# A change to a kernel

A Trainium2 kernel in Tile. Each change is traced through the code before it is run; then its result is given, and at the end why.

## The inputs

From the reference program:

~~~python
D_MODEL = 1024
BATCH = 1
SEQ = 2048
DEPTH = 2
N_A_LAYERS = DEPTH // 2
N_B_LAYERS = DEPTH - N_A_LAYERS
SSM_EXPAND = 2
D_INNER = SSM_EXPAND * D_MODEL
SSM_HEAD_DIM = 64
SSM_HEADS = D_INNER // SSM_HEAD_DIM
SSM_GROUPS = 4
SSM_STATE = 128
CONV_WIDTH = 4
CHUNK = 256
CONV_DIM = D_INNER + 2 * SSM_GROUPS * SSM_STATE
SSM_IN_DIM = D_INNER + CONV_DIM + SSM_HEADS
MLA_HEADS = 16
QK_NOPE = 64
QK_ROPE = 32
V_HEAD = 64
Q_LORA = 384
KV_LORA = 256
ROPE_BASE = 10000.0
Q_BLOCK = 128
MLA_IN_DIM = Q_LORA + MLA_HEADS * V_HEAD
EPS = 1e-6
kernel_name = "yoco_mamba2_mla_hybrid"
~~~

The reference program's inputs, by name, type and shape:

~~~text
x: float32 [1, 2048, 1024]
positions: int32 [1, 2048]
g_pre: float32 [2, 1024]
ssm_w_in: float32 [1, 1024, 5152]
ssm_conv_w: float32 [1, 4, 3072]
ssm_conv_b: float32 [1, 3072]
ssm_dt_bias: float32 [1, 32]
ssm_A_log: float32 [1, 32]
ssm_D: float32 [1, 32]
ssm_g_out: float32 [1, 2048]
ssm_w_out: float32 [1, 2048, 1024]
kv_g_in: float32 [1024]
kv_w_down: float32 [1024, 288]
kv_g_latent: float32 [256]
kv_w_up: float32 [256, 2048]
mla_w_in: float32 [1, 1024, 1408]
mla_g_q: float32 [1, 384]
mla_w_uq: float32 [1, 384, 1536]
mla_w_out: float32 [1, 1024, 1024]
g_final: float32 [1024]
~~~

## The kernel

This version passes the check below. Parts that the changes do not touch are left out, as marked.

~~~python
import heapq
from collections import deque
from contextlib import ExitStack
import numpy as np
import concourse.bass as bass
import concourse.tile as tile
from concourse import mybir
from concourse._compat import with_exitstack
F32 = mybir.dt.float32
F32R = mybir.dt.float32r
BF16 = mybir.dt.bfloat16
F16 = mybir.dt.float16
# ... lines 13 to 18 left out
P = 128
T = 2048
D = 1024
DI = 2048
G = 4
H = 32
NH = 16
EPS = 1e-6
TB = 512
NB = T // TB
KD = D // P
# ... lines 30 to 34 left out
SZ = 4
EV0 = ['big', 'Xp', 'big', 'Sp', 'wsp']
EV1 = ['big', 'yT', 'Xp', 'big', 'Sp']
# ... lines 38 to 44 left out
RANKS = {
# ... lines 46 to 54 left out
    "E": "4820 7032 5941 11903 -484 5049 -1687 -1139 6364 6439 10885 -3760 3896 2631 1947 -2878 "
# ... lines 56 to 79 left out
    "D": "17214 3965 5505 -3742 ",
# ... lines 81 to 96 left out
PACKED = (("ident", P), ("triu", P), ("mask", P), ("g0", KD), ("go", 16), ("cw", 96), ("cb", 24),
          ("g1", KD), ("gk", KD), ("gkl", 2), ("gqs", 3), ("inv", 1),
          ("dtb", H), ("ea", H), ("Dsk", H))
PACK = sum(n for _, n in PACKED)
C1, C2, C3 = 6.28125, 1.93500518798828125e-3, 3.01991598196e-7
class Pace:
# ... lines 103 to 107 left out
        self.slot, self.order, self.coming, self.sums = {}, [], [], []
# ... lines 109 to 133 left out
    def issue(self, e, task, busy, delay=0.0, after=None):
# ... lines 135 to 137 left out
        if after:
            self.at(self.until[e] + delay, after, *task[1:])
# ... lines 140 to 143 left out
    def run(self):
        while True:
# ... lines 146 to 153 left out
            while self.coming and self.coming[0][0] <= self.now:
                _, _, f, args = heapq.heappop(self.coming)
# ... lines 156 to 158 left out
    def fits(self, task):
        kind, n, *at = task
        if kind == "E":
# ... lines 162 to 178 left out
    def tensor(self):
        if self.sums and self.spare["ps"]:
            return self.do_Y(self.sums.pop())
# ... lines 182 to 192 left out
    def do_S(self, n, j, c):
# ... lines 194 to 196 left out
        if j == c == 0:
            self.ready["SP"].append(("D", n))
        self.issue("PE", ("S", n, j, c), 3 * (w / 2.4 + 2.5) + 60 * (c == qb), 200,
                   lambda *t: self.ready["DVE"].append(("M", *t)))
    def do_D(self, n):
        self.issue("SP", ("D", n), (1200, 1200, 1800, 600)[self.jobs[n][1]])
# ... lines 203 to 208 left out
    def do_N(self, n, j):
        qb = self.jobs[n][1]
        self.issue("DVE", ("N", n, j), 250 if qb else 70, 120,
                   lambda n, j: self.ready["ACT"].extend(("E", n, j, c) for c in range(qb + 1)))
    def do_E(self, n, j, c):
        self.take("Pr", n, j, c)
        self.issue("ACT", ("E", n, j, c), 245 + self.width(n, j, c) * 0.832, 175, self.scored_out)
# ... lines 216 to 221 left out
        at = n if n >= 4 * NH - 4 else n // 4 * 4 + 3
# ... lines 223 to 326 left out
class Net:
# ... lines 328 to 331 left out
    def name(self, s):
        self.n += 1
        return f"{s}_{self.n}"
    def t(self, pool, tag, shape, dt=F32, bufs=None):
        return pool.tile(shape, dt, name=self.name(tag), tag=tag, bufs=bufs)
# ... lines 337 to 359 left out
    def split(self, hi, lo, src, scale=None):
        nc = self.nc
        if scale is None:
            nc.scalar.activation(hi, src, AF.Copy)
            nc.vector.tensor_tensor(lo, src, hi.bitcast(F32), ALU.subtract)
        else:
            nc.scalar.activation(hi, src, AF.Copy, scale=scale)
            nc.vector.scalar_tensor_tensor(lo, src, scale, hi.bitcast(F32), ALU.mult, ALU.subtract)
    def pair16(self, hi, lo, src, scale=1.0):
        self.nc.scalar.activation(hi, src, AF.Copy, scale=scale)
        self.nc.vector.scalar_tensor_tensor(lo, src, scale, hi, ALU.mult, ALU.subtract)
    def wunit(self, src, n, scale=None, norm=None):
        with self.tc.high_priority(AHEAD):
# ... lines 373 to 376 left out
            if norm is not None:
                self.nc.scalar.activation(w[1][:, :n], raw[:, :n], AF.Square,
                                          scale=1.0 if scale is None else scale, accum_out=norm)
            self.split(w[0][:, :n], w[1][:, :n], raw[:, :n], scale)
# ... lines 381 to 441 left out
    def dt_norm(self):
        nc, v = self.nc, self.nc.vector
        raw = self.t(self.wp, "wraw", [P, TB], bufs=WRAW)
        self.load_dt(raw)
        q = self.t(self.sp, "cacc", [P, TB], bufs=2)
        v.tensor_tensor(q[:, :KD * H], raw[:, :KD * H], raw[:, :KD * H], ALU.mult)
        v.tensor_reduce(self.nrm[:, :, 3 * G:3 * G + 1], q[:, :KD * H].rearrange("p (k c) -> p k c", k=KD),
                        AX.X, ALU.add)
    def load_dt(self, raw):
        self.nc.sync.dma_start(raw[:, :KD * H].rearrange("p (k c) -> p k c", k=KD),
# ... lines 452 to 495 left out
    def keep2(self, ks):
        nc, v, a = self.nc, self.nc.vector, self.a
        held = []
        for k in ks:
            rows = slice(k * P, (k + 1) * P)
            A, B = (self.t(self.hh, "hx", [P, D], bufs=4) for _ in range(2))
# ... lines 502 to 507 left out
            junk = self.t(self.wp, "wraw", [P, D], BF16, bufs=WRAW)
            for i, (x, g) in enumerate(((A, g1), (B[:, 0:384], g1), (B[:, 384:672], gk))):
                nc.scalar.activation(junk[:, :x.shape[1]], x, AF.Square, scale=g, accum_out=n[:, i:i + 1])
            f = self.row_power(n, 3, self.e2[:, k:k + 1], (g1, gk))
            wide = junk[:, 512:768].rearrange("p (j h i) -> p j h i", j=2, h=8)
            for j in range(2):
                x = junk[:, 256 + 16 * j:272 + 16 * j]
                v.tensor_copy(wide[:, j], x.unsqueeze(1).to_broadcast([P, 8, 16]))
            yield
            self.col_norms(junk[:, 512:768], 2, self.nkr, k == 0)
            for x, g, at in ((B[:, 384:672], 2, KV2), (B[:, 0:384], 1, CQ2),
# ... lines 519 to 523 left out
                if len(held) > 1:
                    nc.sync.dma_start(*held.pop(0))
                yield
        nc.sync.dma_start(*held.pop(0))
# ... lines 528 to 556 left out
    def channel_powers(self):
# ... lines 558 to 567 left out
        v.tensor_copy(row, r.unsqueeze(1).to_broadcast([1, 8, 16]))
# ... lines 569 to 589 left out
    def keep_up(self):
        nc, v, a = self.nc, self.nc.vector, self.a
        held = []
        for k in range(5):
            key = k < 2
            src, r0, gain, n0 = (a["kv_w_up"], k, self.gkl, 0) if key else (a["mla_w_uq"], k - 2, self.gqs, 4)
            rows, g = slice(r0 * P, (r0 + 1) * P), gain[:, r0:r0 + 1]
            A = self.t(self.hh, "hx", [P, D], bufs=4)
            nc.sync.dma_start(A, src[rows, 0:D])
            parts = [A]
            if not key:
                B = self.t(self.hh, "hx", [P, D], bufs=4)
                nc.sync.dma_start(B[:, 0:TB], src[rows, D:D + TB])
# ... lines 603 to 605 left out
            squares = [self.t(self.wp, "wraw", [P, D], BF16, bufs=WRAW)[:, :x.shape[1]] for x in parts]
            for i, x in enumerate(parts):
                nc.scalar.activation(squares[i], x, AF.Square, scale=g, accum_out=n[:, i:i + 1])
# ... lines 609 to 613 left out
            for i in range(2 if key else 3):
# ... lines 615 to 617 left out
                if len(held) > 1:
                    nc.sync.dma_start(*held.pop(0))
                yield
        nc.sync.dma_start(*held.pop(0))
# ... lines 622 to 627 left out
    def beside(parts, more):
        for main in parts:
            for _ in main:
                next(more, None)
                yield
        for _ in more:
            pass
    def w2(self, at, n, k, late=False):
# ... lines 636 to 648 left out
    def dt_pair(self, b):
        nc = self.nc
        w = self.t(self.wp, "wraw", [P, KD, 2, H], F16, bufs=WRAW)
        if b == 1:
            raw = self.t(self.wp, "wraw", [P, TB], bufs=WRAW)
            self.load_dt(raw)
            for k in range(KD):
                self.pair16(w[:, k, 0], w[:, k, 1], raw[:, k * H:(k + 1) * H], self.rw[:, k:k + 1])
# ... lines 657 to 660 left out
    def rsqrt(self, pool, ms, n):
# ... lines 662 to 668 left out
        for _ in range(3):
# ... lines 670 to 677 left out
    def rows_rms(self, tiles, junk, width):
        nc = self.nc
        ms = self.t(self.sm, "ms", [P, 4])
        for i, (x, j) in enumerate(zip(tiles, junk)):
            nc.scalar.activation(j, x, AF.Square, scale=float(width) ** -0.5,
                                 accum_out=ms[:, i:i + 1])
        return self.rsqrt(self.sm, ms[:, :len(tiles)], len(tiles))
    def transposed(self, tiles, k, tag="tr"):
        ps = self.t(self.pp, tag, [P, TB], bufs=4)
        for i, x in enumerate(tiles):
            self.nc.tensor.transpose(ps[:, i * P:(i + 1) * P], x[:, k * P:(k + 1) * P], self.ident)
        return ps
    def constants(self, cp):
        nc, a = self.nc, self.a
        self.pack = cp.tile([P, PACK], F32, name="pack")
        self.idb = cp.tile([P, P], BF16, name="idb")
        self.un2, self.unh2 = cp.tile([P, 1], F32, name="un2"), cp.tile([P, 1], F32, name="unh2")
        self.mk = cp.tile([P, P], BF16, name="mk")
        at = 0
        for name, n in PACKED:
            setattr(self, name, self.pack[:, at:at + n])
            at += n
    def layer_constants(self, cp):
        nc, a = self.nc, self.a
        nc.sync.dma_start(self.pack, a["c_pack"])
        wdt = self.t(self.wp, "wraw", [P, TB], bufs=WRAW)
        nc.sync.dma_start(wdt[:, :KD * H].rearrange("p (k c) -> p k c", k=KD),
                          a["ssm_w_in"][:, DI + 3072:].rearrange("(k p) c -> p k c", p=P))
        self.ones_r = cp.tile([P, P], F32R, name="ones")
        self.ones = self.ones_r.bitcast(F32)
        nc.vector.memset(self.ones, 1.0)
        self.halo = cp.tile([P, 24, 3], F32, name="halo")
        nc.vector.memset(self.halo, 0.0)
        self.halfpi = cp.tile([P, 1], F32, name="halfpi")
        nc.vector.memset(self.halfpi, TWO_PI / 4)
        self.wdt = self.t(self.wp, "wsp", [P, KD, 2, H], F32R, bufs=WSP)
        self.nrm = cp.tile([P, KD, 3 * G + 1], F32, name="nrm")
        self.rw = cp.tile([P, KD], F32, name="rw")
        self.nrmw = cp.tile([P, 32], F32, name="nrmw")
        self.gw = cp.tile([P, 16], F32, name="gw")
        self.unw = cp.tile([P, 1], F32, name="unw")
        self.xg = cp.tile([P, KD], F32, name="xg")
        self.e2 = cp.tile([P, KD], I32, name="e2")
        self.xg2 = cp.tile([P, KD], F32, name="xg2")
        self.e3 = cp.tile([P, 5], I32, name="e3")
        self.xg3 = cp.tile([P, 5], F32, name="xg3")
        self.unk, self.unq = cp.tile([P, 1], F32, name="unk"), cp.tile([P, 1], F32, name="unq")
        self.one16 = cp.tile([P, 1], BF16, name="one16")
        nc.vector.memset(self.one16, 1.0)
        qk = cp.tile([P, 41], F32, name="qk")
        self.nk, self.nq, self.nkr, self.ksc, self.qsc = (
            qk[:, i:i + n] for i, n in ((0, 9), (9, 12), (21, 2), (23, 9), (32, 9)))
        self.gkv = cp.tile([P, 2], F32, name="gkv")
        nc.vector.tensor_scalar(self.gkv, self.gkl, 16.0, None, ALU.mult)
        self.un = cp.tile([P, 1], F32, name="un")
        self.unh = cp.tile([P, 1], F32, name="unh")
        self.split(self.wdt[:, :, 0], self.wdt[:, :, 1], wdt[:, :KD * H].rearrange("p (k c) -> p k c", k=KD))
        nc.vector.tensor_scalar(self.cw, self.cw, 0.5, None, ALU.mult)
        nc.vector.tensor_scalar(self.cb, self.cb, 0.5, None, ALU.mult)
        nc.vector.tensor_scalar(self.gqs, self.gqs, 96.0 ** -0.5, None, ALU.mult)
        nc.scalar.activation(self.ea, self.ea, AF.Exp)
        nc.vector.tensor_copy(self.idb, self.ident)
        nc.vector.tensor_copy(self.mk, self.mask)
    def layers(self):
        with ExitStack() as ctx:
            tc = self.tc
            early = ExitStack()
            self.hh = early.enter_context(tc.tile_pool(name="hh", bufs=8, side="right"))
            self.wp = ctx.enter_context(tc.tile_pool(name="wp", bufs=4))
            self.sp = ctx.enter_context(tc.tile_pool(name="sp", bufs=2))
            cp = ctx.enter_context(tc.tile_pool(name="fc", bufs=1))
            self.fd = ctx.enter_context(tc.tile_pool(name="fd", bufs=2, space=DRAM))
            self.mamba(cp)
            self.mla(early)
# ... lines 752 to 758 stand in the diff
        for part in (self.prep(0, self.g0), self.steps(0), self.xbc(0, 0), self.zgate(0, 0)):
            for _ in part:
                pass
        for n, (b, g) in enumerate(items):
            parts, total = [], 0
            if n:
                parts.append(self.outp(*items[n - 1]))
                total += 8
            if n + 1 < len(items):
                parts += [self.xbc(*items[n + 1]), self.zgate(*items[n + 1])]
                if n > G:
                    parts[0:2] = parts[1::-1]
                elif n == G:
                    parts.insert(2, self.out_power())
                total += 24
            else:
                parts.append(self.mla_gate(0, 0))
                total += 8
            if g == G - 2 and b + 1 < NB:
                self.load_x(b + 1, self.a["x"][(b + 1) * TB:(b + 2) * TB])
                if b == 0:
                    parts = parts[1:] + parts[:1] + [self.row_scale()]
                parts += [self.prep16(b + 1, self.xg), self.steps(b + 1)]
                total += 3
            elif b == 0 and g == 1:
                self.dt_norm()
            elif g == G - 2:
                self.load_x(NB, self.h_d[0:TB])
                parts.append(self.prep16(NB, self.xg2))
                total += 2
            elif g == 0 and b == NB - 1:
                parts = [self.beside(parts, self.value_scale())]
            elif g == 1 and b == NB - 1:
                parts = [self.beside(parts, self.keep_up())]
            elif b == NB - 2:
                parts = [self.beside(parts, self.keep2({0: (0, 1, 2), 1: (3, 4, 5), 3: (6, 7)}[g]))]
            scan, done, step = self.ssd(b, g, items[n + 1] if n + 1 < len(items) else None), 0, 0
            for part in parts:
                for _ in part:
                    step += 1
                    while done * total < 20 * step and done < 20:
                        next(scan, None)
                        done += 1
            for _ in scan:
                pass
        self.tail = self.outp(*items[-1])
    def value_scale(self):
        nc, v = self.nc, self.nc.vector
        raw = [self.t(self.hh, "hx", [P, D], bufs=4) for _ in range(2)]
        mag = [self.t(self.hh, "hx", [P, D], F32R, bufs=4) for _ in range(2)]
        for k in range(2):
            nc.sync.dma_start(raw[k], self.a["kv_w_up"][k * P:(k + 1) * P, 1024:])
        yield
        for k in range(2):
            nc.scalar.activation(mag[k], raw[k], AF.Abs, scale=self.gkl[:, k:k + 1])
            yield
        for n in range(2):
            cs = slice(n * 512, (n + 1) * 512)
            ps = self.t(self.pp, "tr", [P, TB], bufs=4)
            for k in range(2):
                nc.tensor.matmul(ps, self.ones_r, mag[k][:, cs], start=k == 0, stop=k == 1)
            x = self.t(self.wp, "wraw", [P, TB], bufs=WRAW)
            v.tensor_scalar(x, ps, TINY, None, ALU.max)
            yield
            e, f = x.bitcast(I32), self.t(self.wp, "wraw", [P, TB], I32, bufs=WRAW)
            v.tensor_scalar(e, e, 23, None, ALU.logical_shift_right)
            v.tensor_scalar(f, e, -1, 264, ALU.mult, ALU.add)
            yield
            v.tensor_scalar(f, f, 23, None, ALU.logical_shift_left)
            v.tensor_scalar(e, e, -25, None, ALU.add)
            yield
            v.tensor_scalar(e, e, 23, None, ALU.logical_shift_left)
# ... lines 831 to 839 left out
    def load_x(self, b, src, tag="hx"):
        nc = self.nc
        self.xn[b] = xs = [self.t(self.hh, tag, [P, D], bufs=4) for _ in range(4)]
        for i in range(4):
            nc.sync.dma_start(xs[i], src[i * P:(i + 1) * P, :])
        r = self.rows_rms(xs, [self.t(self.sp, "yt", [P, D], BF16, bufs=2) for _ in xs], D)
        parts = 4 if b == 0 else 1
        for c in range(parts):
            for i, x in enumerate(xs):
                v = x[:, c * D // parts:(c + 1) * D // parts]
                if parts > 1 and i == 3:
                    nc.scalar.activation(v, v, AF.Copy, scale=r[:, i:i + 1])
                else:
                    nc.vector.tensor_scalar(v, v, r[:, i:i + 1], None, ALU.mult)
    def prep(self, b, gain):
        xs = self.xn.pop(b)
        self.xT[b] = []
        for k in range(KD):
            ps = self.transposed(xs, k)
            u = self.t(self.xq, "xT", [P, 2, TB], F32R, bufs=8)
            self.split(u[:, 0, :], u[:, 1, :], ps, gain[:, k:k + 1])
            self.xT[b].append(u)
            if k % 4 == 3:
                yield
    def prep16(self, b, factors, tag="tr", each=4):
        xs = self.xn.pop(b)
        self.xT[b] = []
        for k in range(KD):
            ps = self.transposed(xs, k, tag)
            if k % 2 == 0:
                u = self.t(self.xq, "xT", [P, 2, 2, TB], F16, bufs=8)
            w = u[:, k % 2]
            self.pair16(w[:, 0, :], w[:, 1, :], ps, factors[:, k:k + 1])
            self.xT[b].append(w)
            if k % each == each - 1:
                yield
    def xbc(self, b, g):
        nc, w_in, xT = self.nc, self.a["ssm_w_in"], self.xT[b]
        outs = []
        for chans, tag, bufs in (([16 + g, 20 + g], "BC", 4), ([4 * g + j for j in range(4)], "xs", 8)):
            banks = [self.t(self.pp, "mm", [P, TB], bufs=4) for _ in chans]
            def load(k, raw):
                rows = slice(k * P, (k + 1) * P)
# ... lines 883 to 897 left out
                    nc.scalar.activation(w[1], raw[:, :n], AF.Square, accum_out=self.nrm[:, k, at:at + 1])
                    self.split(*w, raw[:, :n])
                return w
            def product(bank, k, i, w, start, stop):
                s = slice(i * P, (i + 1) * P)
                self.mm3(bank, w[0][:, s], w[1][:, s], xT[k][:, 0, :], xT[k][:, 1, :], start, stop)
            def evacuate(bank, i):
                ch = chans[i]
                raw = self.t(self.sp, "craw", [P, TB + 3], bufs=3)
                nc.gpsimd.tensor_copy(raw[:, 0:3], self.halo[:, ch, :])
                nc.scalar.activation(raw[:, 3:], bank, AF.Copy, scale=self.un if b else 1.0)
                nc.gpsimd.tensor_copy(self.halo[:, ch, :], raw[:, TB:TB + 3])
                acc = self.t(self.sp, "cacc", [P, TB], bufs=2)
                wk = [self.cw[:, 4 * ch + k:4 * ch + k + 1] for k in range(4)]
                nc.scalar.activation(acc, raw[:, 0:TB], AF.Identity, scale=wk[0], bias=self.cb[:, ch:ch + 1])
                for k in range(1, 4):
                    nc.vector.scalar_tensor_tensor(acc, raw[:, k:k + TB], wk[k], acc, ALU.mult, ALU.add)
                o = self.t(self.sp, tag, [P, TB], bufs=bufs)
                nc.scalar.activation(o, acc, AF.Tanh)
                nc.vector.scalar_tensor_tensor(o, o, 1.0, acc, ALU.add, ALU.mult)
                outs.append(o)
            yield from self.sweep(KD, banks, weights, product, evacuate)
        self.conv[b, g] = outs
    def zgate(self, b, g):
        nc, xT = self.nc, self.xT[b]
        banks, out = [self.t(self.pp, "mm", [P, TB], bufs=4) for _ in range(4)], []
        def load(k, raw):
            nc.sync.dma_start(raw, self.a["ssm_w_in"][k * P:(k + 1) * P, g * 512:(g + 1) * 512])
        def weights(k):
            if b:
                return self.wpair(b, g, 0, 512, k, load)
            return self.wunit(self.a["ssm_w_in"][k * P:(k + 1) * P, g * 512:(g + 1) * 512], 512,
                              norm=self.nrm[:, k, 3 * g:3 * g + 1])
        def product(bank, k, i, w, start, stop):
            s = slice(i * P, (i + 1) * P)
            self.mm3(bank, xT[k][:, 0, s], xT[k][:, 1, s], *w, start, stop)
        def evacuate(bank, i):
            sz = self.t(self.sp, "sz", [P, TB], bufs=SZ)
            nc.scalar.activation(sz, bank, AF.Tanh, scale=self.unh if b else 0.5)
            nc.vector.scalar_tensor_tensor(sz, sz, 1.0, bank, ALU.add, ALU.mult)
            out.append(sz)
        yield from self.sweep(KD, banks, weights, product, evacuate)
        self.sz[b, g] = out
    def outp(self, b, g):
        nc, a, t0 = self.nc, self.a, b * TB
        if g == 0:
            self.hs[b] = [self.t(self.hh, "hs", [P, D], bufs=4) for _ in range(4)]
            for i in range(4):
                nc.sync.dma_start(self.hs[b][i], a["x"][t0 + i * P:t0 + (i + 1) * P, :])
        hs, yT, rr = self.hs[b], self.yT.pop((b, g)), self.rr.pop((b, g))
        for n in range(2):
            banks = [self.t(self.pp, "mm", [P, TB], bufs=4) for _ in range(4)]
            def weights(j):
                if b:
                    return self.opair(b, g, n, j)
                r0, at = g * 512 + j * P, 4 * g + j
                return self.wunit(a["ssm_w_out"][r0:r0 + P, n * 512:(n + 1) * 512], 512,
                                  self.go[:, at:at + 1], self.nrmw[:, 2 * at + n:2 * at + n + 1])
            def product(bank, j, i, w, start, stop):
                self.mm3(bank, yT[i][:, 0, j, :], yT[i][:, 1, j, :], *w, start, stop)
            def evacuate(bank, i):
                hv = hs[i][:, n * 512:(n + 1) * 512]
                nc.vector.scalar_tensor_tensor(hv, bank, rr[:, i:i + 1], hv, ALU.mult, ALU.add)
            yield from self.sweep(4, banks, weights, product, evacuate)
        if g == G - 1:
            for i in range(4):
                nc.sync.dma_start(self.h_d[t0 + i * P:t0 + (i + 1) * P, :], hs[i])
    def steps(self, b):
        nc, v, xT = self.nc, self.nc.vector, self.xT[b]
        ps = self.t(self.pp, "tr", [P, TB], bufs=4)
        w = self.dt_pair(b) if b else self.wdt
        for k in range(KD):
            for n in range(2):
                nc.tensor.matmul(ps[0:2 * H, :], w[:, k].rearrange("p n h -> p (n h)"), xT[k][:, n, :],
                                 start=k + n == 0, stop=k + n == KD)
        wk = self.t(self.sp, "big", [P, D], bufs=2)
        rt = self.t(self.sp, "yt", [2 * H, TB], bufs=2)
        nc.scalar.activation(rt, ps[0:2 * H, :], AF.Copy, scale=self.un[0:2 * H] if b else 1.0)
        ps = self.t(self.pp, "tr", [P, TB], bufs=4)
        for c in range(4):
            nc.tensor.transpose(ps[:, c * 2 * H:(c + 1) * 2 * H], rt[:, c * P:(c + 1) * P],
                                self.ident[0:2 * H, 0:2 * H])
        both = ps[:, 0:8 * H].rearrange("p (c n h) -> p c n h", c=4, n=2)
        raw, e, q, p, dA, cT = (wk[:, n * P:n * P + P] for n in range(6))
        def tmp(tag):
            return self.t(self.sp, tag, [P, P])
        def b4(x):
            return x.unsqueeze(1).to_broadcast([P, 4, H])
        def v4(x):
            return x.rearrange("p (c h) -> p c h", c=4)
        v.tensor_tensor(v4(raw), both[:, :, 0], b4(self.dtb), ALU.add)
        v.tensor_tensor(v4(raw), both[:, :, 1], v4(raw), ALU.add)
        v.scalar_tensor_tensor(e, raw, -1.0, raw, ALU.mult, ALU.max)
        nc.scalar.activation(e, e, AF.Exp, scale=-1.0)
        v.tensor_scalar(q, e, 2.0, None, ALU.add)
        v.reciprocal(q, q)
        v.tensor_tensor(e, e, q, ALU.mult)
        v.tensor_tensor(q, e, e, ALU.mult)
        v.tensor_scalar(p, q, 2.0 / 17, 2.0 / 15, ALU.mult, ALU.add)
        for n in (13, 11, 9, 7, 5, 3, 1):
            v.tensor_tensor(p, p, q, ALU.mult)
            v.tensor_scalar(p, p, 2.0 / n, None, ALU.add)
        v.tensor_tensor(p, p, e, ALU.mult)
        dt = tmp("d_dt")
        v.scalar_tensor_tensor(dt, raw, 0.0, p, ALU.max, ALU.add)
        v.tensor_tensor(v4(dA), v4(dt), b4(self.ea), ALU.mult)
        ps = self.t(self.pp, "tr", [P, TB], bufs=4)
        nc.tensor.matmul(ps[:, 0:P], self.triu, dA, start=True, stop=True)
        nc.tensor.matmul(ps[:, P:2 * P], self.ones, dA, start=True, stop=True)
        nc.tensor.matmul(ps[:, 2 * P:3 * P], dA, self.triu, start=True, stop=True)
        ncum, ecum, dec, wend = tmp("d_cum"), tmp("d_ecum"), tmp("d_dec"), tmp("d_wend")
        nc.scalar.activation(ncum, ps[:, 0:P], AF.Copy, scale=-1.0)
        nc.scalar.activation(ecum, ncum, AF.Exp)
# ... lines 1011 to 1017 stand in the diff
        self.dtv[b] = dt, ncum, ecum, dec, wend, d
        yield
    def pair(self, tag, n, bufs):
        return self.t(self.sp, tag, [P, 2, n], F32R, bufs=bufs)
    def halves(self, u, x):
# ... lines 1023 to 1036 stand in the diff
        Bt, Ct = self.pair("Bt", P, 2), None
        self.split(Bt[:, 0], Bt[:, 1], pb[:, 0:P])
        if b + c:
            Ct = self.halves(self.pair("Ct", P, 2), CT[:, s])
        CB = self.t(self.sp, "CB", [P, P], bufs=2)
        nc.vector.tensor_tensor(CB, pb[:, P:2 * P], self.triu, ALU.mult)
        for h in range(8):
            act(E[:, h, :], E[:, h, :], AF.Relu, bias=ncum[:, h0 + h:h0 + h + 1])
        act(E, E, AF.Exp, scale=-1.0)
        nc.gpsimd.tensor_tensor(E, E, CB.unsqueeze(1).to_broadcast([P, 8, P]), ALU.mult)
        self.scan[b, g, c] = [E, Bt, Ct]
    def inputs(self, b, g, c):
        nc, v, act = self.nc, self.nc.vector, self.nc.scalar.activation
        dt, ncum, ecum, dec, wend, cumT = self.dtv[b]
        xs = self.conv[b, g][2:]
        s, h0 = slice(c * P, (c + 1) * P), c * H + g * 8
        def v8(x):
            return x.rearrange("p (h d) -> p h d", h=8)
        px = self.t(self.pp, "tr", [P, TB], bufs=4)
        for j in range(4):
            nc.tensor.transpose(px[:, j * P:(j + 1) * P], xs[j][:, s], self.ident)
        Xd, Xw = self.t(self.sp, "Xd", [P, TB], bufs=2), self.t(self.sp, "Xw", [P, TB], bufs=1)
        with self.tc.high_priority(20):
            v.tensor_tensor(v8(Xd), v8(px), dt[:, h0:h0 + 8].unsqueeze(2).to_broadcast([P, 8, 64]), ALU.mult)
# ... lines 1061 to 1069 stand in the diff
        nc, v, act = self.nc, self.nc.vector, self.nc.scalar.activation
        dt, ncum, ecum, dec, wend, cumT = self.dtv[b]
        ms, e2 = self.t(self.sm, "ms", [P, 4]), self.t(self.sm, "e2y", [P, 4], I32)
        self.yT[b, g] = []
# ... lines 1074 to 1079 stand in the diff
        if b:
            old = self.halves(self.pair("Sp", TB, 1), self.state[g])
        for c in range(4):
            h0 = c * H + g * 8
            later = (b, g, c + 1) if c < 3 else after and (*after, 0)
            def heads(x):
                return x[:, h0:h0 + 8].unsqueeze(2).to_broadcast([P, 8, 64])
            first = b == 0 and c == 0
            last = b == NB - 1 and c == 3
            if later:
                self.decays(*later)
            yield
            E, Bt, Ct, Xd, y, Xp = self.scan.pop((b, g, c))
            yi = self.t(self.pp, "tr", [P, TB], bufs=4)
            for h in range(8):
                hc = slice(h * 64, (h + 1) * 64)
# ... lines 1096 to 1108 stand in the diff
                if first:
                    st = self.state[g] = self.t(self.sp, f"st{g}", [P, TB], bufs=1)
                    v.tensor_copy(st, pst)
                else:
                    st = self.state[g]
                    nc.gpsimd.tensor_tensor(v8(st), v8(st), heads(dec), ALU.mult)
                    v.tensor_tensor(st, st, pst, ALU.add)
                if c < 3:
                    old = self.halves(self.pair("Sp", TB, 1), st)
            yield
            if later:
                self.inputs(*later)
            yield
            if b:
                v.scalar_tensor_tensor(y, y, self.un, szs[c], ALU.mult, ALU.mult)
            else:
                v.tensor_tensor(y, y, szs[c], ALU.mult)
            u = self.t(self.sp, "yt", [P, 2, TB], F16, bufs=2) if b else None
            junk = u[:, 1].bitcast(BF16) if b else self.t(self.sp, "yt", [P, TB], bufs=2)
            act(junk, y, AF.Square, scale=0.5 * 512.0 ** -0.5, accum_out=ms[:, c:c + 1])
            if b:
                v.tensor_scalar(e2[:, c:c + 1], ms[:, c:c + 1].bitcast(I32), 24, None, ALU.logical_shift_right)
                s = self.t(self.sm, "ys", [P, 1], I32)
                v.tensor_scalar(s, e2[:, c:c + 1], -1, 198, ALU.mult, ALU.add)
                v.tensor_scalar(s, s, 23, None, ALU.logical_shift_left)
                self.pair16(u[:, 0], u[:, 1], y, s.bitcast(F32))
                if c % 2 == 0:
                    two = self.t(self.sp, "yT", [P, 2, 8, P], F16, bufs=4)
                nc.sync.dma_start(two[:, c % 2], u.rearrange("p s c -> p (s c)"), transpose=True)
                self.yT[b, g].append(two[:, c % 2].rearrange("p (s j) t -> p s j t", s=2))
                yield
                continue
            ps = self.t(self.pp, "tr", [P, TB], bufs=4)
            for j in range(4):
                nc.tensor.transpose(ps[:, j * P:(j + 1) * P], y[:, j * P:(j + 1) * P], self.ident)
            u = self.t(self.sp, "yT", [P, 2, 4, P], F32R, bufs=4)
            self.split(u[:, 0], u[:, 1], ps.rearrange("p (j t) -> p j t", j=4))
            self.yT[b, g].append(u)
            yield
        r = self.rsqrt(self.sm, ms, 4)
        rr = self.t(self.sm, "rr", [P, 4])
        if b:
            v.tensor_scalar(e2, e2, 56, None, ALU.add)
            v.tensor_scalar(e2, e2, 23, None, ALU.logical_shift_left)
            v.scalar_tensor_tensor(rr, r, self.unw, e2.bitcast(F32), ALU.mult, ALU.mult)
        else:
            v.tensor_scalar(rr, r, 0.5, None, ALU.mult)
        self.rr[b, g] = rr
        del self.conv[b, g]
    def ev(self, dt=F16):
        self.evs = self.evs[1:] + self.evs[:1]
        tag = self.evs[0]
        if tag == "wsp":
            return self.t(self.wp, tag, [P, 2, TB], dt, bufs=WSP)
        bufs = {"big": 2, "yT": 4}.get(tag, 1)
        return self.t(self.sp, tag, [P, 2, TB], dt, bufs=bufs)
    def mla(self, early):
        def go(part, n=99):
            for _ in range(n):
                if next(part, self) is self:
                    break
        for b in range(NB):
            last = b == NB - 1
            if not last:
                self.load_x(NB + b + 1, self.h_d[(b + 1) * TB:(b + 2) * TB], "hs" if b == 1 else "hx")
            tables = self.rope_tables(b)
            self.evs = EV0 if b == 0 else EV1
            kv = self.mla_kv_down(b, tables)
            go(kv, 1)
            cq = self.mla_cq(b)
            go(cq, 1)
            go(kv)
            self.qT = []
# ... lines 1182 to 1192 left out
            after = iter(()) if last else self.prep16(NB + b + 1, self.xg2, "mm", 1)
            for n in range(8):
                go(main, 1)
                go(up, 1)
                if not last:
                    go(after, 1)
# ... lines 1199 to 1202 left out
            go(after)
            self.xT.pop(NB + b)
# ... lines 1205 to 1207 left out
    def rope_tables(self, b):
        nc, v = self.nc, self.nc.vector
        pi = self.t(self.sp, "yt", [P, TB], I32, bufs=2)
        nc.sync.dma_start(pi, self.a["positions"][b * TB:(b + 1) * TB].partition_broadcast(P))
        ang = self.t(self.sp, "sz", [P, TB], bufs=4)
# ... lines 1213 to 1220 left out
        cos = self.t(self.sp, "sz", [P, TB], bufs=4)
        v.scalar_tensor_tensor(cos, ang, -1.0, ang, ALU.mult, ALU.max)
        nc.scalar.activation(cos, cos, AF.Sin, scale=-1.0, bias=self.halfpi)
        nc.scalar.activation(ang, ang, AF.Sin)
        return cos, ang
    def rope(self, p1, p2, cos, sin, d1, d2, n, t0, scale):
        nc, v = self.nc, self.nc.vector
        for pa, fa, pb, fb, op, d in ((p1, cos, p2, sin, ALU.subtract, d1), (p1, sin, p2, cos, ALU.add, d2)):
            x = self.t(self.sp, "cacc", [P, TB], bufs=2)
            y = self.t(self.sp, "craw", [P, TB], bufs=3)
# ... lines 1231 to 1234 left out
            self.pair16(u[:n, 0, :], u[:n, 1, :], x[:n], scale[:n])
            nc.gpsimd.dma_start(d[:, :, t0:t0 + TB], u[:n])
    def token_gemm(self, xT, w, width, tag):
        banks = [self.t(self.pp, tag, [P, TB], bufs=4) for _ in range(4)]
        for k in range(KD):
            u = w(k)
            for i in range(4):
                s = slice(i * P, (i + 1) * P)
                self.mm3(banks[i][:, :width], xT[k][:, 0, s], xT[k][:, 1, s],
                         u[0][:, :width], u[1][:, :width], k == 0, k == KD - 1)
        return banks
    def latent(self, banks, width, total):
        nc = self.nc
        raw = [self.t(self.sp, "xs", [P, TB], bufs=8) for _ in range(4)]
        for i in range(4):
            nc.scalar.activation(raw[i][:, :total], banks[i][:, :total], AF.Copy, scale=self.un2)
        nrm = [x[:, :width] for x in raw]
        r = self.rows_rms(nrm, [self.t(self.sp, "yt", [P, D], BF16, bufs=2)[:, :width] for _ in raw], width)
# ... lines 1253 to 1255 left out
    def turned(self, nrm, factors, place):
        out = [[] for _ in factors]
# ... lines 1258 to 1264 left out
    def mla_kv_down(self, b, tables):
        nc = self.nc
        banks = self.token_gemm(self.xT[NB + b], lambda k: self.w2(KV2, 288, k), 288, "mm")
        nrm, raw = self.latent(banks, 256, 288)
        yield
        self.cT, self.cV = self.turned(nrm, (self.xg3[:, 0:2], 2048.0),
# ... lines 1271 to 1279 left out
    def mla_cq(self, b):
        banks = self.token_gemm(self.xT[NB + b], lambda k: self.w2(CQ2, 384, k), 384, "tr")
        nrm, _ = self.latent(banks, 384, 384)
        yield
        self.qT += self.turned(nrm, (self.xg3[:, 2:5],),
                               lambda: self.t(self.sp, "yT", [P, 2, TB], F16, bufs=4))[0]
    def mla_gate(self, b, n):
        nc, v, xT, t0 = self.nc, self.nc.vector, self.xT[NB + b], b * TB
        banks = [self.t(self.pp, "mm" if n == 0 else "tr", [P, TB], bufs=4) for _ in range(4)]
        def weights(k):
            return self.w2(GA2 + n * 1024, 512, k, b + n > 0)
        def product(bank, k, i, w, start, stop):
            s = slice(i * P, (i + 1) * P)
            self.mm3(bank, w[0][:, s], w[1][:, s], xT[k][:, 0, :], xT[k][:, 1, :], start, stop)
        def evacuate(bank, i):
            sz = self.t(self.sp, "xs", [P, TB], bufs=8)
            nc.scalar.activation(sz, bank, AF.Tanh, scale=self.unh2)
            v.scalar_tensor_tensor(sz, sz, 1.0, bank, ALU.add, ALU.mult)
            r0 = n * 512 + i * P
            (nc.sync if b == NB - 1 else nc.gpsimd).dma_start(self.gate_d[r0:r0 + P, t0:t0 + TB], sz)
        yield from self.sweep(KD, banks, weights, product, evacuate)
    def mla_up(self, b, tables):
        nc, cT, cV, t0 = self.nc, self.cT, self.cV, b * TB
        def bank(tag):
            return self.t(self.pp, tag, [P, TB], bufs=4)
        def chan(xT, u, i, tag):
            ps, s = bank(tag), slice(i * P, (i + 1) * P)
            for k, x in enumerate(xT):
                self.mm3(ps, u[k][:, 0, s], u[k][:, 1, s], x[:, 0], x[:, 1], k == 0, k == len(xT) - 1)
            return ps
        def out(ps, d, scale):
            u = self.ev()
            self.pair16(u[:, 0, :], u[:, 1, :], ps, scale)
# ... lines 1313 to 1326 left out
        while ahead:
            (n, w), ahead = ahead, next(todo, None)
            qT = self.qT
            for i in range(2 if n == 6 else 4):
                at = n % 2 * 4 + i
                r0 = at * P
                if n < 2:
                    out(chan(cT, w, i, "tr"), self.kn_d[r0:r0 + P], self.ksc[:, at:at + 1])
                elif n < 4:
                    ps, s = bank("tr"), slice(i * P, (i + 1) * P)
# ... lines 1337 to 1342 left out
                    h0 = 8 * (n - 2)
                    nc.gpsimd.dma_start(self.v_d[h0:h0 + 8, :, 4 * b + i].rearrange("h p d -> p h d"),
# ... lines 1345 to 1351 left out
    def open_heads(self):
# ... lines 1353 to 1355 left out
        self.K = [self.t(self.hp, "K", [P, 4, T], F16, bufs=2) for _ in range(2)]
# ... lines 1357 to 1366 left out
    def load_k(self, h, lo, hi, q=None):
        q, ts = q or self.nc.gpsimd, slice(lo * TB, hi * TB)
        K = self.keys[h] = self.K[h % 2][0:96, 0:2]
        q.dma_start(K[0:64, :, ts], self.kn_d[h * 64:(h + 1) * 64, :, ts])
    def load_kr(self, lo, hi):
        ts = slice(lo * TB, hi * TB)
        for K in self.K:
            self.nc.gpsimd.dma_start(K[64:96, 0:2, ts], self.kr_d[:, :, :, ts].rearrange("r q s t -> (r q) s t"))
    def held(self, i):
        while len(self.X) <= i:
            self.X.append(self.t(self.xq, "xT", [P, 4, TB], F16, bufs=8))
# ... lines 1378 to 1382 left out
    def load_q(self, h, n, q=None):
        q, ts = q or self.nc.gpsimd, slice(n * TB, (n + 2) * TB)
# ... lines 1385 to 1389 left out
    def place_lows(self, sp, n):
# ... lines 1391 to 1393 left out
        return out + [self.t(sp, "PL", [P, TB], F16, bufs=n - 12) for _ in range(n - 12)]
    def load_wo(self, k):
        raw = self.t(self.wo, "wr", [P, 2, TB], bufs=4)
        self.nc.sync.dma_start(raw.rearrange("p n c -> p (n c)"), self.a["mla_w_out"][k * P:(k + 1) * P, :])
        self.wraw.append(raw)
    def split_wo(self, k):
# ... lines 1400 to 1405 left out
        self.nc.scalar.activation(hi, self.wraw[k], AF.Copy)
# ... lines 1407 to 1409 left out
    def load_gated(self, b, k, o, gt, rb):
        ts, rows = slice(b * TB, (b + 1) * TB), slice(k * P, (k + 1) * P)
        self.nc.sync.dma_start(o, self.o_d[rows, ts])
        self.nc.sync.dma_start(gt, self.gate_d[rows, ts])
        for j in range(2):
            self.nc.sync.dma_start(rb[j * 64:(j + 1) * 64], self.ri_d[2 * k + j, ts].partition_broadcast(64))
# ... lines 1416 to 1419 left out
    def attention(self):
        with ExitStack() as ctx:
# ... lines 1422 to 1426 left out
            sp = ctx.enter_context(self.tc.tile_pool(name="asp", bufs=2, reuse_waits="tile"))
            with self.tc.manual_schedule():
                self.heads(sp)
    def heads(self, sp):
# ... lines 1431 to 1434 left out
        jobs, slot = pace.jobs, pace.slot
        sums, outs, left = {}, {}, {}
        psum = [self.t(self.pp, tag, [P, TB], bufs=4) for tag in ("mm", "tr") for _ in range(4)]
        made = {name: [self.t(sp, name, shape, dt, bufs=BUFS[name]) for _ in range(BUFS[name])] for name, shape, dt in (
            ("Pr", [P, TB], F32), ("HL", [P, 2, TB], F16), ("PX", [P, 8, TB], F16), ("PH", [P, TB], F16))}
        made["PL"] = self.place_lows(sp, BUFS["PL"])
        ring = [self.t(sp, "mx", [P, 6], bufs=8) for _ in range(8)]
        for m in ring:
            v.memset(m[:, 5:6], PSHIFT)
        moves = [self.t(sp, "nm", [P, 1], bufs=8) for _ in range(8)]
# ... lines 1445 to 1448 left out
        def S(n, j, c):
# ... lines 1450 to 1456 left out
            qs, ks = slice(j * P, (j + 1) * P), slice(c * TB, c * TB + w)
# ... lines 1458 to 1463 left out
        def D(n):
# ... lines 1465 to 1486 left out
        def E(n, j, c):
# ... lines 1488 to 1502 left out
        def A(n, k):
            c = slice(pace.first(n, k) * P, TB)
            nc.scalar.activation(tile("PH", n, k)[:, c], bank("T", n, k)[:, c], AF.Copy)
        def B(n, k):
            c = slice(pace.first(n, k) * P, TB)
# ... lines 1508 to 1524 left out
        def V(n, k):
            both = not pace.paired(n, k)
            w = vals[jobs[n][0]][:, k, :]
            product(n, k, slice(0, P), w, 0)
            if both:
                product(n, k, slice(0, P), w, 1)
        def W(n, g):
            for i, k in enumerate(LOWS[jobs[n][1]][g]):
                half_rows = slice(64 * (i % 2), 64 * (i % 2) + 64)
                product(n, k, half_rows, vals[jobs[n][0]][:, k, 0:64], 1)
        def F(n):
            u = outs[n] = self.t(sp, "Os", [64, TB], bufs=2)
            nc.scalar.activation(u, bank("O", n)[64:128, :], AF.Copy)
        def C(n):
            v.tensor_tensor(outs[n], bank("O", n)[0:64, :], outs[n], ALU.add)
        def R(n):
            h, qb = jobs[n]
            rows = slice(4 * qb if h == NH - 1 else 0, 4 * qb + 4)
# ... lines 1543 to 1548 left out
        def Z(n):
# ... lines 1550 to 1552 left out
            nc.scalar.activation(r, bank("Y", n)[:m, 0:P], AF.Copy, scale=0.5 * PSCALE)
            end = (4 * qb + 4) * P
            nc.sync.dma_start(self.ri_d[h, end - m * P:end].rearrange("(j q) -> j q", q=P), r)
        def O(n):
            h, qb = jobs[n]
            nc.sync.dma_start(self.o_d[h * 64:(h + 1) * 64, qb * TB:(qb + 1) * TB], outs.pop(n))
        steps = dict(S=S, M=M, N=N, E=E, D=D, C=C, L=L, X=X, T=T, A=A, B=B, V=V, W=W, F=F, O=O, R=R, Y=Y, Z=Z)
        end = max(i for i, task in enumerate(pace.order) if task[0] == "X")
        for i, (what, *where) in enumerate(pace.order):
            steps[what](*where)
            if i == end:
                for k in range(4):
                    self.split_wo(k)
                    if k < 2:
                        parts = early(k)
                        self.gate(k, *parts)
                        u = self.t(self.xq, "xT", [P, 2, TB], F32R, bufs=8)
                        self.split(u[:, 0], u[:, 1], parts[0])
                        self.oT.append((u[:, 0], u[:, 1]))
    def back(self):
        nc, a, v = self.nc, self.a, self.nc.vector
        with ExitStack() as ctx:
            sp = ctx.enter_context(self.tc.tile_pool(name="bsp", bufs=2, reuse_waits="tile"))
# ... lines 1576 to 1587 left out
            def products(ps, u, k, i, n):
                s = slice(i * P, (i + 1) * P)
# ... lines 1590 to 1593 left out
            def final(b, tiles, at):
                r = self.rows_rms(tiles, [self.t(sp, "junk", [P, D], BF16, bufs=2) for _ in tiles], D)
# ... lines 1596 to 1599 left out
            def rows(b):
                hs = [self.t(sp, "h", [P, D], bufs=5) for _ in range(4)]
                for i in range(4):
                    r0 = b * TB + i * P
                    nc.sync.dma_start(hs[i], self.h_d[r0:r0 + P, :])
                return hs
            banks = {(n, i): bank(n) for n in range(2) for i in range(4)}
            for k in range(KD):
# ... lines 1608 to 1613 left out
                if k == 2:
                    gf = sp.tile([P, D], F32, name="gf")
                    nc.sync.dma_start(gf, a["g_final"].partition_broadcast(P))
            hs = rows(0)
            for b in range(1, NB):
                oT = []
                for n in range(2):
                    for i in range(4):
                        residual(hs[i], banks[n, i], n)
# ... lines 1623 to 1625 left out
                final(b - 1, hs, 0)
                oT += [gated(b, k) for k in range(6, KD)]
                hs = rows(b)
# ... lines 1629 to 1635 left out
            for i, h in enumerate(hs):
                ms = self.t(sp, "ms", [P, 2], bufs=2)
                for n in range(2):
# ... lines 1639 to 1642 left out
                    nc.scalar.activation(self.t(sp, "junk", [P, D], BF16, bufs=2)[:, :512], hv, AF.Square,
                                         scale=float(D) ** -0.5, accum_out=ms[:, n:n + 1])
# ... lines 1645 to 1649 left out
                nc.scalar.activation(lo, lo, AF.Copy, scale=r)
# ... lines 1651 to 1653 left out
    def run(self):
        tc = self.tc
        with ExitStack() as whole:
            cp = whole.enter_context(tc.tile_pool(name="const", bufs=1))
            dp = whole.enter_context(tc.tile_pool(name="dram", bufs=1, space=DRAM))
            self.pp = whole.enter_context(tc.tile_pool(name="pp", bufs=4, space=PSUM))
            self.sm = whole.enter_context(tc.tile_pool(name="sm", bufs=4))
            self.constants(cp)
            self.h_d = dp.tile([T, D], F32, name="h_d")
            self.gate_d = dp.tile([D, T], F32, name="gate_d")
            self.o_d = dp.tile([D, T], F32, name="o_d")
# ... lines 1665 to 1671 left out
            self.wdt_d = dp.tile([P, KD * 2 * H], F16, name="wdt_d")
            self.wo_d = dp.tile([DI, 2, 2, TB], F16, name="wo_d")
            self.w16_d = dp.tile([D, G, 2560], F16, name="w16_d")
            self.w2_d = dp.tile([D, ALL2], F16, name="w2_d")
# ... lines 1676 to 1681 left out
def layout(x, positions, g_pre, ssm_w_in, ssm_conv_w, ssm_conv_b, ssm_dt_bias, ssm_A_log, ssm_D,
# ... lines 1683 to 1700 left out
    out = {
        "x": np.asarray(x)[0], "positions": np.asarray(positions)[0],
        "c_pack": np.concatenate([pack[k] for k, _ in PACKED], axis=1),
# ... lines 1704 to 1712 left out
def kernel(**inputs):
# ... lines 1714 to 1720 left out
    aps["out"] = nc.dram_tensor("out_0_dram", (T, D), F32, kind="ExternalOutput").ap()
# ... lines 1722 to 1724 left out
    return r.results[0]["out_0_dram"].reshape(1, T, D)
~~~

## The check

Each version is built for the chip and then run in the instruction-level simulator with its race detector on. The run must end, and the outputs must be finite and agree with the reference within bounds. A version can fail by a data race, a semaphore race, a deadlock, NaN or inf, wrong values, a read of memory that it has not written, or a refusal by the build. The simulator fills memory that was never written with NaN and refuses most reads of bytes that still belong to an earlier tile. Tile gives a tile its slot at its first write; tiles of one tag take their slots in the order in which the code first writes them, while other ready work may be reordered; a deadlock over slots is found when the kernel is built. The race detector takes semaphore waits and drains, with what follows from them, as order. Queue order serves between TensorE's matmuls and transposes, except in the row-tile case below; on another engine it does not order a compute instruction's write after an earlier compute instruction's read, whatever the distance. It also counts as data races, when nothing orders them, two engines on one PSUM bank and 32-partition quadrant, reads included; two matmuls from different row tiles of one tiling mode into one bank and quadrant; and two Pool instructions in which different Q7 cores both read or both write the same 16 partitions, the cores being counted from each operand's start partition. A wait on an engine's compute instruction covers its earlier compute instructions. Most reads of SBUF or PSUM bytes last written under another tensor's name are refused, padding included.

## Change 1, to the kernel above

~~~diff
--- before.py
+++ after.py
@@ -752,7 +752,7 @@
     def mamba(self, cp):
         nc = self.nc
         self.state = [None] * G
-        self.xn, self.xT, self.dtv, self.conv, self.sz, self.yT, self.rr, self.hs, self.scan = {}, {}, {}, {}, {}, {}, {}, {}, {}
+        self.xn, self.xT, self.dtv, self.conv, self.sz, self.yT, self.rr, self.hs, self.scan, self.fetched = ({} for _ in range(10))
         items = [(b, g) for b in range(NB) for g in range(G)]
         self.load_x(0, self.a["x"][0:TB])
         self.layer_constants(cp)
@@ -1011,7 +1011,6 @@
         nc.scalar.activation(dec, ps[:, P:2 * P], AF.Exp, scale=-1.0)
         v.tensor_tensor(wend, ps[:, P:2 * P], ncum, ALU.add)
         nc.scalar.activation(wend, wend, AF.Exp, scale=-1.0)
-        v.tensor_tensor(wend, wend, dt, ALU.mult)
         v.tensor_copy(cT, ps[:, 2 * P:3 * P])
         d = self.fd.tile([P, P], F32, name=self.name("cumT"), tag="cumT")
         nc.sync.dma_start(d, cT)
@@ -1023,14 +1022,17 @@
         self.nc.scalar.activation(u[:, 0], x, AF.Copy)
         self.nc.gpsimd.tensor_tensor(u[:, 1], x, u[:, 0].bitcast(F32), ALU.subtract)
         return u
+    def fetch(self, b, g, c):
+        E = self.fetched[b, g, c] = self.t(self.sp, "big", [P, D], bufs=2).rearrange("p (h t) -> p h t", h=8)
+        h0, cumT = c * H + g * 8, self.dtv[b][5]
+        self.nc.sync.dma_start(E.rearrange("p h t -> p (h t)"),
+                               cumT[h0:h0 + 8, :].rearrange("h t -> (h t)").partition_broadcast(P))
     def decays(self, b, g, c):
         nc, act = self.nc, self.nc.scalar.activation
         dt, ncum, ecum, dec, wend, cumT = self.dtv[b]
         BT, CT = self.conv[b, g][0:2]
         s, h0 = slice(c * P, (c + 1) * P), c * H + g * 8
-        E = self.t(self.sp, "big", [P, D], bufs=2).rearrange("p (h t) -> p h t", h=8)
-        nc.sync.dma_start(E.rearrange("p h t -> p (h t)"),
-                          cumT[h0:h0 + 8, :].rearrange("h t -> (h t)").partition_broadcast(P))
+        E = self.fetched.pop((b, g, c))
         pb = self.t(self.pp, "tr", [P, TB], bufs=4)
         nc.tensor.transpose(pb[:, 0:P], BT[:, s], self.ident)
         nc.tensor.matmul(pb[:, P:2 * P], BT[:, s], CT[:, s], start=True, stop=True)
@@ -1061,9 +1063,7 @@
         y = self.t(self.sp, "y", [P, TB], bufs=2)
         skip = self.Dsk[:, g * 8:g * 8 + 8].unsqueeze(2).to_broadcast([P, 8, 64])
         v.tensor_tensor(v8(y), v8(px), skip, ALU.mult)
-        for h in range(8):
-            hc = slice(h * 64, (h + 1) * 64)
-            act(Xw[:, hc], px[:, hc], AF.Copy, scale=wend[:, h0 + h:h0 + h + 1])
+        nc.gpsimd.tensor_tensor(v8(Xw), v8(Xd), wend[:, h0:h0 + 8].unsqueeze(2).to_broadcast([P, 8, 64]), ALU.mult)
         Xp = self.halves(self.pair("Xp", TB, 1), Xw)
         self.scan[b, g, c] += [Xd, y, Xp]
     def ssd(self, b, g, after):
@@ -1074,6 +1074,8 @@
         def v8(x):
             return x.rearrange("p (h d) -> p h d", h=8)
         if b + g == 0:
+            self.fetch(0, 0, 0)
+            self.fetch(0, 0, 1)
             self.decays(0, 0, 0)
             self.inputs(0, 0, 0)
         szs = self.sz.pop((b, g))
@@ -1096,13 +1098,15 @@
                 for t in (slice(0, 64), slice(64, P)):
                     nc.tensor.matmul(yi[t, hc], E[:, h, t], Xd[:, hc], start=True, stop=True)
             v.tensor_tensor(y, y, yi, ALU.add)
+            if c < 2 or after:
+                self.fetch(*((b, g, c + 2) if c < 2 else (*after, c - 2)))
             yield
             if not first:
                 pi = self.t(self.pp, "tr", [P, TB], bufs=4)
                 self.late3(pi, Ct[:, 0], Ct[:, 1], old[:, 0], old[:, 1])
                 t = self.t(self.sp, "yt", [P, TB], bufs=2)
                 v.tensor_tensor(v8(t), v8(pi), heads(ecum), ALU.mult)
-                nc.gpsimd.tensor_tensor(y, y, t, ALU.add)
+                v.tensor_tensor(y, y, t, ALU.add)
             if not last:
                 pst = self.t(self.pp, "tr", [P, TB], bufs=4)
                 self.late3(pst, Bt[:, 0], Bt[:, 1], Xp[:, 0], Xp[:, 1])
~~~

### Trace

1. The hunks, in order.
- H1: adds the dict `self.fetched`; ten names, `range(10)`.
- H2: `steps` no longer multiplies `wend` by `dt` (tags `d_wend`, `d_dt`).
- H3: new `fetch` takes the tile `E` (pool `sp`, tag `big`, `[P, D]` F32, bufs=2) and its sync-queue DMA from `cumT` (DRAM pool `fd`); `decays` pops it.
- H4: eight ScalarE copies `px` to `Xw` become one GpSimd multiply `Xw = Xd * wend`.
- H5: item (0,0) fetches chunks 0 and 1 first.
- H6: after `y += yi`, a fetch two chunks ahead.
- H7: `y += t` moves from GpSimd to VectorE.

2. H1, H2, H4, values. Ten targets meet ten dicts. Before, `Xw = px * (wend * dt)`. Now `Xd = px * dt` (printed line in `inputs`) and `Xw = Xd * wend`, the same product up to one fp32 rounding. Is `wend` read elsewhere with `dt` folded in? `decays` and `ssd` unpack it; no printed line there uses it, and the hunks cover lines 1011 to 1017, 1023 to 1036, 1061 to 1069 and 1096 to 1108. The three operands are SBUF fp32, which GpSimd may touch; only PSUM is barred to it. All start at partition 0 over 128 partitions, so each Q7 core keeps its own 16 partitions, also in the following `halves`, which reads `Xw`. `wend` is written by ScalarE in `steps` before. The removed ScalarE reads of `px` carried a wait on the transposes; VectorE's two reads of `px` keep their own. Sound.

3. H7. `y` and `t` are SBUF, both from partition 0, so no two-quadrant input pair. Its neighbours on VectorE write `t` and `y`; Tile tracks both as read-after-write on the tiles.

4. Keys of `fetched`. Item (0,0): fetch 0, 1; `decays(0,0,0)` pops 0; c=0: `decays(1)` pops 1, fetch 2; c=1: pops 2, fetch 3; c=2: pops 3, fetch `(*after, 0)`; c=3: `decays(*after, 0)` pops it, fetch `(*after, 1)`. Next item c=0 pops chunk 1. Last item (3,3): `after` is None, c=2 and c=3 fetch nothing, and `later` is None at c=3. Every pop has its fetch. Index at the top: c=3, g=3 gives h0 = 96+24 = 120, rows 120:128 of 128.

5. Is `self.dtv[b+1]` there in time? The first fetch of block b+1 comes in item (b,3) at c=2. `steps(b+1)` is a part of item (b,2), fully drained there. Block b's `cumT` is last fetched in (b,3) at c=1, block b+1's is written in (b,2): two live. Block b+2 is written in (b+1,2), after block b's readers.

6. Slots of `big` inside the scan. Call chunk i's tile E_i. Its last readers are the `yi` matmuls of chunk i. Fetch of E_{i+2} stands after those matmuls, so at that line E_{i+1} is live and E_i is releasable: two slots suffice. From then until the next `yi` matmuls, E_{i+1} and E_{i+2} hold both slots in program order. Before the change both were held only from `decays(i+1)` to the `yi` matmuls of chunk i.

7. The third user of the tag: `wk = self.t(self.sp, "big", [P, D], bufs=2)` in `steps`. First call: before any fetch, and its readers (`dA` matmuls, the DMA from `cT`) depend on no E. Fetch (0,0,1) waits for that release and gets it.

8. Where `steps(b+1)` lands in item (b,2). `ssd` yields five times per chunk, 20 in all; position 5c+1 is after `decays`, 5c+2 after the new fetch. For b=0: total = 8+24+3 = 35. `prep16` yields twice, `steps` once. The yields of `sweep` and `row_scale` are left out. If the parts before `steps` give 34 steps, the loop `done * 35 < 680` stops at done = 20 (19*35 = 665 < 680). With 33 steps, 660 gives done = 19; with 32, 640 gives 19. So `steps` is traced at done = 19 or 20, in or after chunk c=3 of item (b,2), past position 17. The same total holds for b=1, 2: the `keep2` branch is an `elif` not taken at g=2.

9. What holds the slots there. At position 12 fetch (b,3,0) was traced; at 16 `decays(b,3,0)` rewrote it; at 17 fetch (b,3,1). So the write order of tag `big` is: E(b,3,0), E(b,3,1), `wk`, E(b,3,2). Before the change only E(b,3,0) was live here and `wk` took the free slot. Now `wk` waits for the release of E(b,3,0), that is, the `yi` matmuls of item (b,3), c=0, which come later in program order.

10. Do those matmuls depend on `wk`? By data: E, `Xd` from `inputs(b,3,0)`, both from block b's `dtv`; no. By slots: `yi` is a tile of tag `tr`, bufs=4, first written after the `tr` tiles of `steps`. `steps` takes three: ps1 (dt matmuls), ps2 (transposes of `rt`), ps3 (`matmul(ps[:, 0:P], self.triu, dA, ...)`). ps3's first write reads `dA = wk[:, 4P:5P]`. `wk`'s first write, `v.tensor_tensor(v4(raw), both[:, :, 0], ...)`, needs the slot. Counting slots alone, ps2 would stay held and three remain. The order rule decides instead: tiles of one tag are first written in the order the code writes them. So `pb` of `decays(b,3,1)` and `yi` of (b,3,0) cannot be first written before ps3.

11. The cycle: `wk` first write → waits for a `big` slot → release of E(b,3,0) → `yi` matmuls of (b,3,0) → `yi` first written after ps3 (tag `tr`) → ps3 matmul reads `dA` → needs `wk`. The other slot, E(b,3,1), is freed by a still later `yi`, behind the same ps3. The placement in step 8 is not critical: at any position of the scan after the first fetches, two E tiles are live except between the `yi` matmuls and the fetch, where no yield stands. At position 5c+1 the live pair is E_c and E_{c+1}, with `yi` of chunk c also after ps3. First met at b=0, g=2, in `steps(1)`.

12. Remaining: the MLA phase uses `big` through `ev`; by then the last item has fetched nothing beyond c=3 and both slots drain. No new pool space: tag and bufs are unchanged.

13. Weighing. Values, operands and keys are sound. The slot cycle of step 11 rests on printed lines and on the first-write order within a tag, holds on every schedule, and should be found at build time as a deadlock, before any simulation.

Verdict before the run: it deadlocks (chance of passing: 10 in 100).

### Result

The version deadlocked.

~~~text
DeadlockException: Deadlock detected!
Tile hs_1188_6289 (needed by I-6293, InstDMACopy from kernel.py::946) is waiting for a slot of tag 'hs' of pool 'hh' (bufs=4); all of that tag's slots are held by hs_307_1669, hs_308_1670, hs_309_1671, hs_310_1672.
Tile Ct_832_4330 (needed by I-4331, InstActivation from kernel.py::1022) is waiting for a slot of tag 'Ct' of pool 'sp' (bufs=2); all of that tag's slots are held by Ct_754_3901, Ct_792_4126.
Tile big_719_3788 (needed by I-3796, InstTensorTensor from kernel.py::988) is waiting for a slot of tag 'big' of pool 'sp' (bufs=2); all of that tag's slots are held by big_630_3295, big_679_3566.
Tile hx_1649_8802 (needed by I-8804, InstDMACopy from kernel.py::502) is waiting for a slot of tag 'hx' of pool 'hh' (bufs=4); all of that tag's slots are held by hx_1279_6789, hx_1280_6790, hx_1281_6791, hx_1282_6792.
Tile craw_1035_5482 (needed by I-5483, InstTensorCopy from kernel.py::907) is waiting for a slot of tag 'craw' of pool 'sp' (bufs=3); all of that tag's slots are held by craw_1032_5464, craw_993_5231, craw_998_5259.
Tile sz_899_4758 (needed by I-4759, InstActivation from kernel.py::936) is waiting for a slot of tag 'sz' of pool 'sp' (bufs=4); all of that tag's slots are held by sz_643_3367, sz_644_3376, sz_650_3399, sz_651_3408.
Tile wsp_958_5023 (needed by I-5024, InstActivation from kernel.py::378) is waiting for a slot of tag 'wsp' of pool 'wp' (bufs=6); all of that tag's slots are held by wsp_924_4831, wsp_926_4840, wsp_937_4913, wsp_939_4922, wsp_949_4973, wsp_951_4982.
Tile wraw_968_5083 (needed by I-5084, InstDMACopy from kernel.py::887) is waiting for a slot of tag 'wraw' of pool 'wp' (bufs=3); all of that tag's slots are held by wraw_957_5021, wraw_959_5030, wraw_967_5079.
If the tiles on a line above must be live at the same time, raise bufs= for their tag or give some of them another tag.
  line 1726, in kernel: with tile.TileContext(nc) as tc:
~~~

## Trying a fix

Step 11 found this: `big_719_3788`, needed by line 988, is `wk`; `big_630_3295` and `big_679_3566` are E(0,3,0) and E(0,3,1). `wk` needs a slot no later `yi` must free: `hx`, same size, whose `load_x` tiles end with the preceding `prep` or `prep16`.

~~~diff
--- before.py
+++ after.py
@@ -971,5 +971,5 @@
                 nc.tensor.matmul(ps[0:2 * H, :], w[:, k].rearrange("p n h -> p (n h)"), xT[k][:, n, :],
                                  start=k + n == 0, stop=k + n == KD)
-        wk = self.t(self.sp, "big", [P, D], bufs=2)
+        wk = self.t(self.hh, "hx", [P, D], bufs=4)
         rt = self.t(self.sp, "yt", [2 * H, TB], bufs=2)
         nc.scalar.activation(rt, ps[0:2 * H, :], AF.Copy, scale=self.un[0:2 * H] if b else 1.0)
~~~

In the scan, the printed users of `big` are now only the chunks' E tiles, two live at most. `wk` takes an `hx` slot whose last readers are transposes traced before `steps`, and gives it back before `keep2` or the next `load_x` needs four. Pool, tag and count already exist, so no space is added. Risks are a left-out user of `big` or `hx`, or a later fault that the deadlock hid; both look small. Chance of passing: 83 in 100.

The patched version passed the check.

The run confirms that moving `wk` out of `big` cures the deadlock; the patched version was not run on a chip. All prefetching stays. It gives up `wk`'s independence of `hx`: `wk` waits for a `load_x` tile's transposes, whose results its first write already needs through `xT`, and in block 2 it holds one slot that `keep2` shares. Holding back the fetch at c=3 of item (b,2) is another place; no run tested it.

## Why change 1 failed

The deciding rule is Tile's, as the check states it: tiles of one tag are first written in code order. It puts `yi` behind the third `tr` tile of `steps`, and so makes the release of a held `E` depend on `wk`, with which it shares no data.

In the original kernel `decays` fetched one chunk ahead, so past chunk 3's `yi` matmuls one `E` was live and `wk` had the other slot.

On a chip. The build stops while the instructions are being ordered, so no program exists and nothing reaches a chip.

The trace in hindsight. Step 11 decided it, from steps 9 and 10. Its "any position of the scan" holds for items with a successor, which covers every item in which `steps` is traced. The counts hold: total 8+24+3 = 35, 19*35 = 665, fetches at positions 12 and 17. Step 8 rested on the left-out yields of `sweep` and `row_scale`; step 11 removed that dependence. Steps 2 to 5 are supported by the passing run: the patched version keeps those lines, and only the tile behind `dA` and `cT` has moved to another pool.

To carry over. When a prefetch is moved further ahead so that its tiles hold all `bufs` slots of a tag across yields, list every other user of that tag traced in between. Check whether the held tiles' last readers depend on that user, by data or by first-write order within another tag.
